# A change to a kernel

A Trainium2 kernel in raw Bass. Each change is traced through the code before it is run; then its result is given, and at the end why.

## The inputs

From the reference program:

~~~python
D_MODEL = 1024
BATCH = 1
SEQ = 256
DEPTH = 2
N_MIXERS = 2
N_RWKV = (DEPTH + N_MIXERS - 1) // N_MIXERS
N_NSA = DEPTH // N_MIXERS
N_VRES = N_RWKV - 1
NORM_EPS = 1e-6
MLP_HIDDEN = 4 * D_MODEL
RWKV_HEAD_DIM = 64
RWKV_HEADS = D_MODEL // RWKV_HEAD_DIM
RWKV_GN_EPS = 64e-5
LORA_DECAY = max(32, int(round(1.8 * D_MODEL ** 0.5 / 32)) * 32)
LORA_ICLR = max(32, int(round(1.8 * D_MODEL ** 0.5 / 32)) * 32)
LORA_VRES = max(32, int(round(1.3 * D_MODEL ** 0.5 / 32)) * 32)
LORA_GATE = max(32, int(round(0.6 * D_MODEL ** 0.8 / 32)) * 32)
NSA_HEAD_DIM = 64
NSA_HEADS = D_MODEL // NSA_HEAD_DIM
NSA_KV_HEADS = NSA_HEADS // 4
NSA_GROUP = NSA_HEADS // NSA_KV_HEADS
CMP_BLOCK = 32
CMP_STRIDE = 16
CMP_HIDDEN = 2 * NSA_HEAD_DIM
SLC_BLOCK = 64
N_SELECT = 16
WINDOW = 512
Q_BLOCK = 64
SEL_BIG = 1e9
NSA_Q_COLS = NSA_HEADS * NSA_HEAD_DIM
NSA_KV_COLS = NSA_KV_HEADS * NSA_HEAD_DIM
NSA_IN_COLS = NSA_Q_COLS + 6 * NSA_KV_COLS + 3 * NSA_HEADS
~~~

The reference program's inputs, by name, type and shape:

~~~text
x: float32 [1, 256, 1024]
mix_norm: float32 [2, 1024]
mlp_norm: float32 [2, 1024]
mlp_w1: float32 [2, 1024, 4096]
mlp_w2: float32 [2, 4096, 1024]
rwkv_mu: float32 [1, 6, 1024]
rwkv_w_in: float32 [1, 1024, 3072]
rwkv_w0: float32 [1, 1024]
rwkv_w1: float32 [1, 1024, 64]
rwkv_w2: float32 [1, 64, 1024]
rwkv_a0: float32 [1, 1024]
rwkv_a1: float32 [1, 1024, 64]
rwkv_a2: float32 [1, 64, 1024]
rwkv_v0: float32 [0, 1024]
rwkv_v1: float32 [0, 1024, 32]
rwkv_v2: float32 [0, 32, 1024]
rwkv_g1: float32 [1, 1024, 160]
rwkv_g2: float32 [1, 160, 1024]
rwkv_k_k: float32 [1, 1024]
rwkv_k_a: float32 [1, 1024]
rwkv_r_k: float32 [1, 16, 64]
rwkv_ln_w: float32 [1, 1024]
rwkv_ln_b: float32 [1, 1024]
rwkv_w_out: float32 [1, 1024, 1024]
nsa_w_in: float32 [1, 1024, 2608]
nsa_cmp_pe: float32 [1, 2, 32, 64]
nsa_cmp_w1: float32 [1, 2, 2048, 128]
nsa_cmp_w2: float32 [1, 2, 128, 64]
nsa_q_norm: float32 [1, 64]
nsa_k_norm: float32 [1, 3, 64]
nsa_w_out: float32 [1, 1024, 1024]
~~~

## The kernel

This version passes the check below. Parts that the changes do not touch are left out, as marked.

~~~python
import math
from contextlib import ExitStack
import concourse.bass as bass
import numpy as np
from concourse import mybir
P = 128
D = 1024
T = 256
FT = D // P
TT = T // P
HID = 4 * D
HT = HID // P
HD = 64
H = D // HD
# ... lines 15 to 20 stand in the diff
CB, CS = 32, 16
NB = T // CS - 1
NQ, NKV = D, HKV * HD
NG = 3 * H
EPS, GN_EPS = 1e-6, 64e-5
# ... lines 26 to 28 left out
FLOOR = -1e25
SLOPES = [2.0 ** (-8.0 * (h + 1) / H) for h in range(H)]
UE = 1024
RING = 4
GW = 256
# ... lines 34 to 53 stand in the diff
    dist = []
    for q in range(TT):
        d = (q * P + i)[:, None] - np.arange((q + 1) * P)[None, :]
        dist.append(np.where(d >= 0, d, FAR))
    cols["dist"] = np.concatenate(dist, 1)
    end = np.arange(16) * CS + CB - 1
    adc = np.empty((P, TT, H, 16))
    for q in range(TT):
        d = (q * P + i)[:, None] - end[None, :]
        d = np.where((d >= 0) & (np.arange(16) < NB)[None, :], d, FAR)
        for h in range(H):
            adc[:, q, h] = -SLOPES[h] * d
    cols["adc"] = adc.reshape(P, -1)
    cols["unit"] = np.eye(P)
    cols["shift"] = np.eye(P, k=1) - np.eye(P)
    cols["last"] = (i[:, None] == P - 1) & (np.arange(2)[None, :] == 0)
    at, off = {}, 0
    for n, v in cols.items():
        at[n] = (off, v.shape[1])
        off += v.shape[1]
    return np.concatenate([np.asarray(v, np.float32) for v in cols.values()], 1), at
# ... lines 75 to 82 stand in the diff
CONST_N = _o
def rwkv_nsa_trunk(nc, t, out):
    f32, r32 = mybir.dt.float32, mybir.dt.float32r
    ALU = mybir.AluOpType
    ACT = mybir.ActivationFunctionType
# ... lines 88 to 91 left out
    def place(name, shape, off=None, dt=f32):
        size = 4 * int(np.prod(shape[1:]))
        if off is None:
            off = base[0]
            base[0] = (off + size + 63) // 64 * 64
        return nc.alloc_sbuf_tensor_at(name, shape, dt, offset=off)
# ... lines 98 to 110 left out
    off = lambda n, b=0: blk + n * BLK + b
# ... lines 112 to 124 left out
    R, K, V = (place(n, [P, FT, T], off(4 + i)) for i, n in enumerate("RKV"))
# ... lines 126 to 139 left out
    sq2 = place("sq2", [P, FT, T], off(15))
    E1 = place("E1", [P, FT, T], off(15))
    E2 = CSm
    E3 = Sg
    kkr = place("kkr", [P, 2, C], misc + 4224)
    AR = place("AR", [P, FT, NCH, 2, C], off(7))
    BK = place("BK", [P, FT, NCH, 2, C], off(9))
# ... lines 147 to 162 stand in the diff
    XS = [place(f"XS{n}", [P, FT // 2, 2, C], misc + 128 + 2048 * n) for n in range(2)]
    STt = [place(f"STt{n}", [P, FT // 2, C], roots + 1024 * n) for n in range(2)]
    ST = [[place(f"ST{n}{b}", [P, FT // 2, C], misc + 4224 + 2048 * n + 1024 * b) for b in range(2)] for n in range(2)]
    spread = place("spread", [P, D], misc + 8320)
# ... lines 167 to 177 left out
    cw2 = place("cw2", [P, 2, 2, HD], off(14))
    gw = place("gw", [P, FT, NG], off(14, 1024))
    perow = place("perow", [2 * CB, 2, HD], off(14, 2560))
# ... lines 181 to 197 left out
    nrq = place("nrq", [P, TT, H], misc + 4224 + 128)
    qsl = place("qsl", [P, TT, 4], misc + 4224 + 256)
    slp = place("slp", [P, 4], misc + 4224 + 384)
    rqT = place("rqT", [H, T], misc + 5248)
    kct = place("kct", [P, 2, T], off(5, 4096))
    vblk = place("vblk", [P, HKV, 4 * HD], off(7))
    Sc = place("Sc", [P, TT, H, 32], off(8))
    PcT = place("PcT", [P, TT, HKV, P], off(8, 4096))
    csm = place("csm", [P, 4, TT, H], off(7, 4096))
# ... lines 207 to 213 left out
    ps = ctx.enter_context(nc.psum_tensor("ps", [P, 8, 512], f32))
    def cc(name, p0=0, p1=P):
        o, w = CONST_AT[name]
        return cst[p0:p1, o:o + w]
# ... lines 218 to 241 left out
    G0, EV0, n, ev = {}, {}, 0, {"act": 0, "dve": 0}
# ... lines 243 to 253 left out
    def sem(name):
        if name not in sems:
            sems[name] = ctx.enter_context(nc.semaphore(name))
        return sems[name]
    with ctx:
# ... lines 259 to 262 left out
        ev_act = sem("ev_act")
# ... lines 264 to 266 left out
        def _(sp):
# ... lines 268 to 271 left out
            def load(u, src):
                s = u % RING if isinstance(u, int) else None
                dst = raw[:, s, :].rearrange("p (k n) -> p k n", n=GW)
                if u >= RING:
                    sp.wait_ge(lo_ready, u - RING + 1)
                sp.dma_start(dst, src).then_inc(raw_in[s], 16)
# ... lines 278 to 299 left out
            def compress_piece(n):
                cs = sem("cmp_in")
                if n == 0:
                    sp.wait_ge(ev_dve, EV0["o0"] + 4)
                if n < 4:
                    a, b = n // 2, n % 2
                    src = t["nsa_cmp_w1"][0].rearrange("b (a l d) m -> a d b l m", a=2, l=CB // 2)[a]
                    sp.dma_start(cw1[64 * a:64 * a + 64, b, :, :], src[:, b, :, :]).then_inc(cs, 16)
# ... lines 308 to 340 left out
        def _(pe):
# ... lines 342 to 401 left out
            def hsel(k):
# ... lines 403 to 466 left out
            quarter_sums(6, lambda k: sq2[:, k, :], range(FT)).then_inc(sem("kk_pe"), 1)
            def between_v(g):
# ... lines 469 to 475 left out
                if g == 2:
                    pe.wait_ge(sem("rk"), 1)
                    pe.wait_ge(sem("kkn_used"), 1)
                    for j in range(4):
                        last = mm(ps[:, 4 + j, :], cc("pair"), t11[:, 2 * j:2 * j + 2, :], start=True, stop=True)
                    last.then_inc(sem("kk_pe"), 1)
            def b_k(c):
                b = 4 + 2 * (c % 2)
                for k in range(FT):
                    last = nc.tensor.transpose(ps[:, b + k // 4, (k % 4) * P:(k % 4 + 1) * P],
                                               BK[:, k, c, :, :], cc("ident"))
                last.then_inc(sem("bkT"), 1)
            def after_v(u):
                if u == 6:
                    pe.wait_ge(sem("bk_ready"), 2)
                    pe.wait_ge(sem("rk_copied"), 1)
# ... lines 492 to 506 stand in the diff
                for n in range(0, 8, 2):
                    k = half * FT // 2 + n // 2
                    if half:
                        pe.wait_ge(sem("g_masked"), n + 2)
                    for c in range(NCH):
                        for e in range(2):
# ... lines 513 to 593 stand in the diff
            def hk(half):
                for k_ in range(FT // 2):
                    for e in range(2):
                        k = half * FT // 2 + k_
                        yield k_, k, e, 2 * k_ + e, slice((2 * k + e) * HD, (2 * k + e + 1) * HD)
            def gn_mean(c):
# ... lines 600 to 603 left out
                mm(ps[:, 6, :], cc("center"), AR[:, :, c, 1, :], start=True, stop=True).then_inc(sem("mean_pe"), 1)
            def gn_var(c):
                pe.wait_ge(sem("y_sq"), c + 1)
                for k in range(FT):
                    last = mm(ps[0:H, 7, 0:C], hsel(k), YQ[:, k, :], start=(k == 0), stop=(k == FT - 1))
# ... lines 609 to 614 left out
            def xs_values(c):
                for half in range(2):
# ... lines 617 to 620 left out
                    for k_, k, e, hd, cols in hk(half):
                        last = mm(ps[at(e), 3 * half, k_ * C:(k_ + 1) * C], Gs[half][:, hd, c, 0:C], UV[:, c, cols],
# ... lines 623 to 625 left out
            def xs_state(c):
                for half in range(2):
                    pe.wait_ge(sem(f"st_ready{half}"), c)
                    for k_, k, e, hd, cols in hk(half):
                        last = mm(ps[at(e), 3 * half, k_ * C:(k_ + 1) * C], AR[at(e), k, c, 0, :],
                                  ST[half][(c - 1) % 2][at(e), k_, :], start=False, stop=True, skip_group_check=True)
# ... lines 632 to 684 left out
            def mlp_pe(n1, n2, hi, lo, x, i_norm):
# ... lines 686 to 692 left out
                with pe.Fori(1, 8) as i:
                    for g in range(2):
                        pe.wait_ge(ev_dve, i * 2 + (EV0[n1] + g - 1))
# ... lines 696 to 698 left out
                done = 0 if n1 == "a1" else 16
                with pe.Fori(0, 2) as i:
                    for g in range(2):
                        pe.wait_ge(ev_dve, i * 2 + (EV0[n2] + g - 1))
                        for j in range(8):
                            if g == 0:
                                pe.wait_ge(sem("hid_ready"), done + 2 * j + 2)
# ... lines 706 to 727 left out
            def between_q(g):
# ... lines 729 to 744 left out
                if g == 2:
                    pe.wait_ge(sem("kd_ready"), 4)
                    pe.wait_ge(sem("hid_rows"), 1)
                    nc.tensor.transpose(ps[:, 7, 0:P], ht[:, :], cc("ident")).then_inc(sem("rows_T"), 1)
# ... lines 749 to 756 left out
            def values(j):
                bank = 6 + j // 2
# ... lines 759 to 796 left out
            def weighted(n):
                j, q, b = items[n]
                g = n // 2
                bank = 6 + g % 2
# ... lines 801 to 820 left out
                    last = nc.tensor.transpose(ps[:, 7, j * P:(j + 1) * P], Sc[:, q, 4 * j:4 * j + 4, :], cc("ident"))
# ... lines 822 to 824 left out
            mm(ps[:, 4, 0:HKV * 16], cc("pair"), gu[:, 0, :], start=True, stop=True).then_inc(sem("nsa_pe"), 1)
# ... lines 826 to 836 left out
                last = nc.tensor.transpose(ps[0:H, 4, q * P:(q + 1) * P], nrq[:, q, :], cc("ident"))
# ... lines 838 to 863 left out
                    last = nc.tensor.transpose(ps[:, 5, q * T + n * P:q * T + (n + 1) * P], kct[:, n, q * P:(q + 1) * P], cc("ident"))
# ... lines 865 to 868 left out
            for n in range(1, len(items)):
# ... lines 870 to 878 left out
                if n == 1:
                    pe.wait_ge(ev_act, EV0["vv"] + 1)
                weighted(n - 1)
                if n == 1:
                    pe.wait_ge(ev_act, EV0["vv"] + 2)
# ... lines 884 to 889 left out
            for q in range(TT):
                for k in range(FT):
                    if q == 0 and k % 2 == 0:
                        pe.wait_ge(ev_dve, EV0["b2"] + k // 2 + 1)
# ... lines 894 to 897 left out
        def _(act):
# ... lines 899 to 906 left out
            def split(u):
# ... lines 908 to 911 left out
                A(whi[:, s, :], raw[:, s, :], ACT.Copy).then_inc(hi_ready, 1)
# ... lines 913 to 915 left out
            def evac8(name, dst, after_first=None):
                for g in range(4):
                    act.wait_ge(unit_used, U0[name] + 2 * g + 2)
                    A(dst[:, 2 * g:2 * g + 2, :], ps[:, 2 * (g % 2):2 * (g % 2) + 2, 0:T], ACT.Copy).then_inc(ev_act, 1)
# ... lines 920 to 931 left out
            def gain_upper(i, name, res, m):
                act.wait_ge(ev_dve, EV0[res] + m + 1)
                for k in (2 * m, 2 * m + 1):
                    A(xh[0][:, k, :], h[:, k, :], ACT.Copy, scale=pv(name, k)).then_inc(sem("xh_part"), 1)
# ... lines 936 to 944 left out
            def upper(x, b, n):
                act.wait_ge(sem("mix_ready"), MIX0[x] + n + 1)
                A(xh[b][:, 2 * n:2 * n + 2, :], mixd[b][:, 2 * n:2 * n + 2, :], ACT.Copy).then_inc(sem("xh_ready"), 1)
# ... lines 948 to 964 left out
            def evac_of(name, dst, g):
                act.wait_ge(unit_used, U0[name] + 2 * g + 2)
                A(dst[:, 2 * g:2 * g + 2, :], ps[:, 2 * (g % 2):2 * (g % 2) + 2, 0:T], ACT.Copy).then_inc(ev_act, 1)
# ... lines 968 to 983 left out
            A(hwa[LD:LD + LI, :], ps[LD:LD + LI, 6, 0:T], ACT.Copy).then_inc(sem("lora_act"), 1)
            ahead(U0["k"] + 1)
            for n in range(4):
                upper("v", 0, n)
# ... lines 988 to 1005 left out
            A(sq2[:, :, :], KK[:, :, :], ACT.Square).then_inc(sem("kksq"), 1)
# ... lines 1007 to 1013 left out
            evac_of("v", V, 0)
            ahead(U0["v"])
            ahead(U0["v"] + 1)
            for g in range(4):
                act.wait_ge(sem("up_pe"), FT + g + 1)
                b = 4 + 2 * (g % 2)
                A(Gt[:, 2 * g:2 * g + 2, :], ps[:, b:b + 2, 0:T], ACT.Copy).then_inc(sem("up_out"), 1)
# ... lines 1021 to 1023 left out
            A(E2[:, :, :], CSm[:, :, :], ACT.Exp, scale=DECAY).then_inc(sem("e2_ready"), 1)
            evac_of("v", V, 1)
            ahead(U0["v"] + 2)
            A(E3[:, :, :], Sg[:, :, :], ACT.Exp, scale=-DECAY).then_inc(sem("e3_ready"), 1)
            ahead(U0["v"] + 3)
# ... lines 1029 to 1061 stand in the diff
                act.wait_ge(sem("mean_pe"), c + 1)
                A(YQ[:, :, :], quarter(ps[:, 6, :]), ACT.Square).then_inc(sem("y_sq"), 1)
                if c:
                    act.wait_ge(sem("y_scaled"), c)
                A(YC[:, :, :], quarter(ps[:, 6, :]), ACT.Copy).then_inc(sem("yc"), 1)
            def gn_sqrt(c):
                act.wait_ge(sem("var_pe"), c + 1)
                A(rst[:, C:2 * C], ps[0:H, 7, 0:C], ACT.Sqrt, bias=tiny[0:H, 1:2], scale=1.0 / HD).then_inc(sem("y_std"), 1)
            def gn_upper(c):
# ... lines 1071 to 1074 left out
                A(yh[:, :, c * C:(c + 1) * C], YF[c % 2][:, :, :], ACT.Copy).then_inc(sem("yh_ready"), 1)
            for c in range(NCH):
                for half in range(2):
# ... lines 1078 to 1080 left out
                    A(XS[half][0:HD, :, 0, :], quarter(ps[0:HD, 3 * half, 0:GW]), ACT.Copy).then_inc(sem(f"x_even{half}"), 1)
# ... lines 1082 to 1084 left out
                A(UV[0:HD, c, 0:512], ps[0:HD, 1, :], ACT.Copy).then_inc(sem("u_sb0"), 1)
# ... lines 1086 to 1088 left out
                for half in range(2):
                    act.wait_ge(sem(f"y_pe{half}"), c + 1)
                    A(AR[:, half * 4:half * 4 + 4, c, 1, :], quarter(ps[:, 3 * half + 2, 0:GW]), ACT.Copy)\
# ... lines 1092 to 1105 left out
            def mlp_act(n1, n2, i_norm, base_, after):
                def split_of(i, gg, j):
# ... lines 1108 to 1110 left out
                    A(whi[:, 2 * gg + j, :], raw[:, 2 * gg + j, :], ACT.Copy).then_inc(hi_ready, 1)
                def square(i, gg):
                    act.wait_ge(ev_dve, i * 2 + (EV0[n1] + gg + 1))
# ... lines 1114 to 1144 left out
            act.wait_ge(ev_dve, EV0["ks"] + 2)
# ... lines 1146 to 1152 left out
            A(qkr[:, 2, :], ps[:, 7, 0:C], ACT.Sqrt, bias=tiny[:, 0:1], scale=1.0 / HD).then_inc(sem("k_root"), 1)
            act.wait_ge(sem("gelu_in"), 1)
            A(gt[:, :], gt[:, :], ACT.Sigmoid, scale=GELU_A).then_inc(sem("gelu_sig"), 1)
            def square_q(half):
                part = slice(4 * half, 4 * half + 4)
                act.wait_ge(ev_dve, EV0["q"] + 2 * half + 2)
# ... lines 1159 to 1161 left out
            for b in range(2):
                for e in range(2):
                    act.wait_ge(sem("kd_ready"), 2 * b + e + 1)
                    own, other = (slice(HD * x, HD * x + HD) for x in (e, 1 - e))
                    view = kd[:, b, :, :].rearrange("p (m a) t -> p m a t", a=2)
                    A(view[other, :, e, :], view[own, :, e, :], ACT.Copy).then_inc(sem("kd_copied"), 1)
# ... lines 1168 to 1174 left out
            for a in range(4):
                o = vblk[32 * a:32 * a + 32, :, a * HD:(a + 1) * HD]
                i_ = ps[32 * a:32 * a + 32, 5, 128:128 + HKV * HD].rearrange("p (j n) -> p j n", n=HD)
                A(o, i_, ACT.Copy).then_inc(sem("vblk_r"), 1)
            act.wait_ge(sem("nsa_pe"), NSA_PE["kc"])
            A(gu[:, 1, :], ps[:, 4, 0:HKV * 16], ACT.Sqrt, bias=tiny[:, 0:1], scale=1.0 / HD).then_inc(sem("kcrs"), 1)
# ... lines 1181 to 1184 left out
            A(rqT[:, :], ps[0:H, 4, 0:T], ACT.Copy, scale=-1.0).then_inc(sem("rqT_ready"), 1)
            def values(b):
# ... lines 1187 to 1190 left out
                A(vt[:, b, 1, :], ps[:, 6 + b, GW:2 * GW], ACT.Copy, scale=ri[:, T + 1:T + 2]).then_inc(ev_act, 1)
            def compressed_copy(q):
                act.wait_ge(sem("nsa_pe"), NSA_PE[f"pct{q}"])
                A(PcT[:, q, :, :].rearrange("p j n -> p (j n)"), ps[:, 7, :], ACT.Copy).then_inc(sem("pct_r"), 1)
# ... lines 1195 to 1206 left out
            def pt_copy(n):
# ... lines 1208 to 1211 left out
                A(PT[:, n % 2, :, 0:q + 1, :].rearrange("p i s t -> p s i t"),
                  ps[:, 4:5 + q, :].rearrange("p s (i t) -> p s i t", t=P), ACT.Copy).then_inc(sem("pt_read"), 1)
            def out_upper(g):
                j, q = g // 2, g % 2
                act.wait_ge(sem("pv_pe"), 2 * g + 2)
                A(xh[1][:, 2 * j:2 * j + 2, q * P:(q + 1) * P], ps[:, 6 + g % 2, 0:2 * P].rearrange("p (m t) -> p m t", t=P),
                  ACT.Copy).then_inc(sem("att_upper"), 1)
            for n in range(len(items) + 2):
# ... lines 1220 to 1223 left out
                if n == 1:
                    act.wait_ge(sem("nsa_pe"), NSA_PE["kct"])
                    A(kct[:, :, :], ps[:, 5, :].rearrange("p (n t) -> p n t", t=T), ACT.Copy).then_inc(sem("kct_copied"), 1)
# ... lines 1227 to 1249 left out
        def _(dve):
# ... lines 1251 to 1267 left out
            v.memset(tiny[:, 3:4], HD * EPS).then_inc(sem("eps_set"), 1)
# ... lines 1269 to 1282 left out
            def lower(x, b, n):
# ... lines 1284 to 1287 left out
            def add_residual(res, g):
                v.tensor_tensor(h[:, 2 * g:2 * g + 2, :], h[:, 2 * g:2 * g + 2, :],
                                ps[:, 2 * (g % 2):2 * (g % 2) + 2, 0:T], ALU.add).then_inc(ev_dve, 1)
# ... lines 1291 to 1355 left out
            dve.wait_ge(ev_act, EV0["k"] + 4)
# ... lines 1357 to 1360 left out
                step(v.tensor_tensor_scan(CSm[:, k, :], cc("chunk"), Sg[:, k, :], 0.0, ALU.mult, ALU.add))
# ... lines 1362 to 1373 left out
            step(v.scalar_tensor_tensor(K[:, :, :], t11[:, :, :], 1.0, K[:, :, :], ALU.add, ALU.mult))
# ... lines 1375 to 1384 left out
            step(v.tensor_tensor(arv(AR, 1), ch(R), ch(E1), ALU.mult))
            step(v.tensor_copy(PC[:, :, :], E1[:, :, :].rearrange("p k (c n) -> p k c n", n=C)[:, :, :, C - 1]))
            dve.wait_ge(sem("e2_ready"), 1)
            step(v.tensor_tensor(arv(BK, 1), ch(K), ch(E2), ALU.mult))
# ... lines 1389 to 1391 left out
            dve.sem_inc(sem("ar_ready"), 1)
# ... lines 1393 to 1400 left out
            v.tensor_tensor(arv(BK, 0), ch(Ai), ch(E2), ALU.mult).then_inc(sem("bk_ready"), 1)
            dve.wait_ge(sem("e3_ready"), 1)
            step(v.scalar_tensor_tensor(arv(AR, 0), ch(KK), -1.0, ch(E3), ALU.mult, ALU.mult))
            settle()
# ... lines 1405 to 1468 stand in the diff
                dve.wait_ge(sem("y_std"), c + 1)
                v.reciprocal(rst[:, 0:C], rst[:, C:2 * C]).then_inc(sem("y_rstd"), 1)
            def gn_scale(c):
                dve.wait_ge(sem("rstd_pe"), c + 1)
# ... lines 1473 to 1478 left out
            for c in range(NCH):
                for half in range(2):
# ... lines 1481 to 1483 left out
                    v.tensor_copy(XS[half][HD:P, :, 1, :], ps[HD:P, 3 * half, 0:GW].rearrange("p (k n) -> p k n", n=C))\
# ... lines 1485 to 1488 left out
                v.tensor_copy(UV[0:HD, c, 512:1024], ps[0:HD, 4, :]).then_inc(sem("u_sb1"), 1)
                if c < NCH - 1:
                    for half in range(2):
                        dve.wait_ge(sem(f"s_pe{half}"), c + 1)
                        s_in = ps[:, 3 * half, 0:GW].rearrange("p (k n) -> p k n", n=C)
                        pc = PC[:, half * 4:half * 4 + 4, c:c + 1].broadcast_to([P, FT // 2, C])
                        if c:
                            step(v.tensor_tensor(STt[half][:, :, :], s_in, ST[half][(c - 1) % 2][:, :, :], ALU.add))
# ... lines 1497 to 1505 left out
            def late(c):
                return YF[c % 2][:, :, :], slice(c * C, (c + 1) * C)
# ... lines 1508 to 1517 left out
            v.tensor_tensor(y, y, t11[:, :, tok], ALU.add).then_inc(sem("y_last"), 1)
# ... lines 1519 to 1529 left out
            v.tensor_tensor(y, y, t11[:, :, tok], ALU.add).then_inc(sem("y_last"), 1)
            late_lower(NCH - 1)
            def residual(name, i, gain, x):
                for g in range(4):
                    dve.wait_ge(unit_used, U0[name] + 2 * g + 2)
                    dve.wait_ge(ev_dve, EV0[name] + g)
# ... lines 1536 to 1548 left out
            def mlp_dve(n1, n2, base_, after):
                def turn(i, gg):
# ... lines 1551 to 1553 left out
                    dve.wait_ge(ev_dve, i * 2 + (EV0[n1] + gg + 1))
# ... lines 1555 to 1565 left out
                for g in range(4):
# ... lines 1567 to 1573 left out
                    dve.wait_ge(ev_dve, EV0[n2] + g)
# ... lines 1575 to 1584 left out
            def scaled(name, g, dst):
                dve.wait_ge(unit_used, U0[name] + 2 * g + 2)
                v.tensor_tensor(dst, ps[:, 2 * (g % 2):2 * (g % 2) + 2, 0:T], normal(2), ALU.mult).then_inc(ev_dve, 1)
# ... lines 1588 to 1605 left out
            dve.wait_ge(ev_dve, EV0["kc"] + 2)
            for b in range(2):
                for j in range(HKV):
                    e, m = j % 2, j // 2
                    for half in range(2):
                        src = kv[HD * e:HD * e + HD, b, m, CS * half:CS * half + CS * NB].rearrange("p (n l) -> p l n", l=CS)
# ... lines 1612 to 1636 left out
            for b in range(2):
                for e in range(2):
                    src = slice(HD * e, HD * e + HD)
# ... lines 1640 to 1732 left out
            def coefficient(n):
                j, q, b = items[n]
                hs = slice(4 * j, 4 * j + 4)
# ... lines 1736 to 1740 left out
            def out_lower(g):
                j, q = g // 2, g % 2
                part = (slice(None), slice(2 * j, 2 * j + 2), slice(q * P, (q + 1) * P))
# ... lines 1744 to 1770 left out
            mlp_dve("b1", "b2", 16, None)
        @block.gpsimd
        def _(pool):
            g = nc.gpsimd
# ... lines 1775 to 1796 stand in the diff
            g.memset(UV[0:HD, :, :], 0.0).then_inc(sem("u_zero"), 1)
            def wide(name):
                return par[:, pcol[name]:pcol[name] + FT].unsqueeze(2).broadcast_to([P, FT, T])
            fold = sem("gate_folded")
            g.tensor_tensor(t11[:, :, :], t11[:, :, :], wide("ln_b"), ALU.add).then_inc(fold, 1)
# ... lines 1802 to 1806 left out
            for c in range(NCH - 2):
                pool.wait_ge(sem("y_scaled"), c + 1)
                tok = slice(c * C, (c + 1) * C)
# ... lines 1810 to 1812 left out
                g.tensor_tensor(y, y, t11[:, :, tok], ALU.add).then_inc(sem("y_gated"), 1)
# ... lines 1814 to 1821 left out
            for n, (q, b) in enumerate([(q, b) for _ in range(HKV) for q in range(TT) for b in range(2)]):
# ... lines 1823 to 1826 left out
                g.tensor_tensor(x, x, cof[:, q, b, 4 * j:4 * j + 4].unsqueeze(2).broadcast_to([P, 4, w]), ALU.mult)\
# ... lines 1828 to 1831 left out
_VECTORS = ["mix_norm", "mlp_norm", "rwkv_mu", "rwkv_w0", "rwkv_a0", "rwkv_k_k", "rwkv_k_a", "rwkv_r_k", "rwkv_ln_w", "rwkv_ln_b"]
_HEAD_VECTORS = ["nsa_q_norm", "nsa_k_norm"]
def kernel(**inputs):
# ... lines 1835 to 1842 left out
    rows = [np.asarray(inputs[name]).reshape(-1, P) for name in _VECTORS]
    rows += [np.tile(np.asarray(inputs[name]).reshape(-1, HD), (1, 2)) for name in _HEAD_VECTORS]
# ... lines 1845 to 1847 left out
    consts, at = constants()
    assert at == CONST_AT and consts.shape[1] == CONST_N
    arrays["in_consts"] = consts
    aps["consts"] = nc.dram_tensor("in_consts", consts.shape, mybir.dt.float32, kind="ExternalInput").ap()
# ... lines 1852 to 1859 left out
~~~

## The check

Each version is built for the chip and then run in the instruction-level simulator with its race detector on. The run must end, and the outputs must be finite and agree with the reference within bounds. A version can fail by a data race, a semaphore race, a deadlock, NaN or inf, wrong values, a read of memory that it has not written, or a refusal by the build. The simulator fills memory that was never written with NaN and refuses most reads of bytes that still belong to an earlier tile.

## Change 1, to the kernel above

~~~diff
--- before.py
+++ after.py
@@ -15,6 +15,7 @@
 C = 64
 NCH = T // C
 SUB = 16
+Q = 32
 LD, LI, LG = 64, 64, 160
 HKV = 4
 GRP = H // HKV
@@ -34,20 +35,20 @@
 def constants():
     i = np.arange(P)
     s = (i % C)[:, None]
-    t = np.arange(C)[None, :]
-    same = (s // SUB) == (t // SUB)
-    same32 = (s // (2 * SUB)) == (t // (2 * SUB))
     tt = np.arange(C)[None, :]
+    r = (i % Q)[:, None]
+    j = np.arange(Q)[None, :]
+    same = (r // SUB) == (j // SUB)
     cols = {
         "ident": np.eye(P),
         "mean": np.full((P, P), 1.0 / D),
         "pair": (i[:, None] // HD) == (i[None, :] // HD),
         "center": np.eye(P) - ((i[:, None] // HD) == (i[None, :] // HD)) / HD,
         "gmask": np.concatenate([s < tt, s <= tt], 1),
-        "lmask16": (s > t) & same,
-        "lmask32": (s > t) & ~same & same32,
-        "lmask64": (s > t) & ~same32,
-        "eye64": s == t,
+        "lmask16": (r > j) & same,
+        "umask16": (r < j) & same,
+        "lmask32": (r > j) & ~same,
+        "eye32": r == j,
         "hsel": np.arange(3 * H - 2)[None, :] == (H - 2 + i // HD)[:, None],
         "chunk": np.broadcast_to(np.arange(T)[None, :] % C != 0, (P, T)),
     }
@@ -75,8 +76,8 @@
 CONST_AT = {}
 CONST_N = 0
 _o = 0
-for _n, _w in (("ident", P), ("mean", P), ("pair", P), ("center", P), ("gmask", 2 * C), ("lmask16", C), ("lmask32", C),
-               ("lmask64", C), ("eye64", C), ("hsel", 3 * H - 2), ("chunk", T),
+for _n, _w in (("ident", P), ("mean", P), ("pair", P), ("center", P), ("gmask", 2 * C), ("lmask16", Q), ("umask16", Q),
+               ("lmask32", Q), ("eye32", Q), ("hsel", 3 * H - 2), ("chunk", T),
                ("dist", P * TT * (TT + 1) // 2), ("adc", TT * H * 16), ("unit", P), ("shift", P), ("last", 2)):
     CONST_AT[_n] = (_o, _w)
     _o += _w
@@ -147,16 +148,17 @@
     UV = place("UV", [P, NCH, D], off(4))
     BKT = place("BKT", [P, NCH, D], off(0))
     Gs = [place(f"Gs{n}", [P, FT, NCH, 2 * C], off([14, 12][n])) for n in range(2)]
-    NP_ = 8
-    NPAIR = FT * NCH // NP_ // 2
-    DP = [place(f"DP{n}", [P, NP_, 2, C], off(12 + n)) for n in range(2)]
-    LT = [place(f"LT{n}", [P, NP_, C], off(12 + n, 4096)) for n in range(2)]
-    E32 = [place(f"E32{n}", [P, NP_, C], off(14 + n)) for n in range(2)]
-    E64 = [place(f"E64{n}", [P, NP_, C], off(14 + n, 4096)) for n in range(2)]
-    INV = {"L": 1, "sq1": 2, "sq2": 3, "add2": 4, "sq3": 5, "add3": 6, "add4": 7, "m32a": 8, "m32b": 9,
-           "m64a": 10, "m64b": 11}
-    NINV, NDVE, NACT, NPOOL = 11, 13, 5, 2
-    Lr = [place(f"Lr{n}", [P, NP_, C], off(6, 2048 * n)) for n in range(2)]
+    NP_ = FT * NCH // 2
+    DP = [place(f"DP{n}", [P, 2, NP_, Q], off(12 + n)) for n in range(2)]
+    LT = [place(f"LT{n}", [P, NP_, Q], off(12 + n, 4096)) for n in range(2)]
+    E32 = [place(f"E32{n}", [P, NP_, Q], off(14 + n)) for n in range(2)]
+    Lr = [place(f"Lr{n}", [P, NP_, Q], off(14 + n, 2048)) for n in range(2)]
+    F64 = [place(f"F64{n}", [P, NP_, Q], off(14 + n, 4096)) for n in range(2)]
+    INV = {"L": 1, "U": 2, "F": 3, "sq1": 4, "sq2": 5, "add2": 6, "sq3": 7, "add3": 8, "add4": 9, "m32a": 10, "m32b": 11,
+           "m64a": 12, "m64b": 13}
+    INV_ACT = {"L": 1, "F": 2, "sq1": 3, "sq2": 4, "m32a": 5, "own": 7, "m64a": 8, "m64b": 9}
+    INV_DVE = {"lower": 1, "upper": 2, "first": 3, "sq1T": 4, "sq2T": 5, "add2": 6, "sq3T": 7, "add3": 8, "add4": 9, "add4T": 10,
+               "m32b": 11, "m32bT": 12, "own": 14, "m64b": 15}
     Rinv = place("Rinv", [P, FT * NCH, C], off(3))
     PC = place("PC", [P, FT, NCH], misc)
     rst = place("rst", [H, 2 * C], off(1, 6144))
@@ -492,15 +494,6 @@
                     b_k(0)
                     b_k(1)
             linear8("v", xh[0], xl[0], "v", between_v, after_unit=after_v)
-            pe.wait_ge(ev_act, EV0["v"] + 4)
-            for q in range(TT):
-                for k in range(FT):
-                    last = nc.tensor.transpose(ps[:, 2 * q + k // 4, (k % 4) * P:(k % 4 + 1) * P],
-                                               V[:, k, q * P:(q + 1) * P], cc("ident"))
-                last.then_inc(sem("vT"), 1)
-            pe.wait_ge(sem("bkt_act"), 1)
-            b_k(2)
-            pe.wait_ge(sem("ar_ready"), 2)
             def at(e):
                 return slice(HD * e, HD * e + HD)
             def g_products(half):
@@ -513,81 +506,98 @@
                             last = mm(ps[:, n + e, c * P:(c + 1) * P], BK[at(e), k, c, :, :], AR[at(e), k, c, :, :],
                                       start=True, stop=True)
                     last.then_inc(sem("g_done"), 1)
-            def inv_bank(s, pair, name):
-                return 4 * s + (NINV * pair + INV[name] - 1) % 4
-            def lower_products(s, pair):
-                p0 = (2 * pair + s) * NP_
-                bank = inv_bank(s, pair, "L")
+            def inv_bank(s, name):
+                return 4 * (1 - s) + (INV[name] + 2 * s - 1) % 4
+            def quad(n):
+                return slice(Q * n, Q * n + Q)
+            def inv_inputs(s, name):
+                bank = inv_bank(s, name)
                 for p in range(NP_):
-                    k, c = (p0 + p) // NCH, p % NCH
+                    k, c = (s * NP_ + p) // NCH, p % NCH
                     for e in range(2):
-                        last = mm(ps[at(e), bank, p * C:(p + 1) * C], AR[at(e), k, c, 0, :], BK[at(e), k, c, 0, :],
-                                  start=True, stop=True)
+                        a, b = AR[at(e), k, c, 0, :], BK[at(e), k, c, 0, :]
+                        if name == "F":
+                            last = mm(ps[quad(2 * e + 1), bank, p * Q:(p + 1) * Q], a[:, quad(1)], b[:, quad(0)], start=True, stop=True)
+                            continue
+                        for r in range(2):
+                            lhs, rhs = (a, b) if name == "L" else (b, a)
+                            last = mm(ps[quad(2 * e + r), bank, p * Q:(p + 1) * Q], lhs[:, quad(r)], rhs[:, quad(r)],
+                                      start=True, stop=True)
                 last.then_inc(sem(f"inv_pe{s}"), 1)
-            def times(s, pair, name, lhs, which):
-                bank = inv_bank(s, pair, name)
+            def times(s, name, lhs, which, moves=((0, 0), (1, 1), (2, 2), (3, 3))):
+                bank = inv_bank(s, name)
                 for p in range(NP_):
-                    for e in range(2):
-                        last = mm(ps[at(e), bank, p * C:(p + 1) * C], lhs[s][at(e), p, :], DP[s][at(e), p, which, :],
+                    for n, m in moves:
+                        last = mm(ps[quad(m), bank, p * Q:(p + 1) * Q], lhs[s][quad(n), p, :], DP[s][quad(n), which, p, :],
                                   start=True, stop=True)
                 last.then_inc(sem(f"inv_pe{s}"), 1)
             def idle_products(bank, count):
                 for n in range(count):
                     mm(ps[:, bank, 0:T], cc("ident"), cc("chunk"), start=True, stop=True)
+            def dve_did(s, name):
+                pe.wait_ge(sem(f"inv_dve{s}"), INV_DVE[name])
+            def act_did(s, name):
+                pe.wait_ge(sem(f"inv_act{s}"), INV_ACT[name])
+            pe.wait_ge(sem("ar_ready"), 2)
+            pe.wait_ge(sem("bkt_act"), 1)
+            pe.wait_ge(sem("bkt_dve"), 1)
+            for name in ("L", "U", "F"):
+                inv_inputs(0, name)
+            pe.wait_ge(ev_act, EV0["v"] + 4)
+            for q in range(TT):
+                for k in range(FT):
+                    last = nc.tensor.transpose(ps[:, 2 * q + k // 4, (k % 4) * P:(k % 4 + 1) * P],
+                                               V[:, k, q * P:(q + 1) * P], cc("ident"))
+                last.then_inc(sem("vT"), 1)
+            dve_did(0, "upper")
+            times(0, "sq1", LT, 0)
+            pe.wait_ge(sem("v_copied"), 2)
+            for k in range(FT):
+                last = nc.tensor.transpose(ps[:, k // 4, (k % 4) * P:(k % 4 + 1) * P], BK[:, k, 2, :, :], cc("ident"))
+            last.then_inc(sem("bkT"), 1)
+            pe.wait_ge(sem("bkt_dve"), 3)
+            inv_inputs(1, "L")
+            inv_inputs(1, "U")
+            pe.wait_ge(sem("bkt_act"), 2)
+            inv_inputs(1, "F")
             both = range(2)
-            for pair in range(NPAIR):
-                def dve_did(s, n):
-                    pe.wait_ge(sem(f"inv_dve{s}"), NDVE * pair + n)
-                def act_did(s, n):
-                    pe.wait_ge(sem(f"inv_act{s}"), NACT * pair + n)
-                def pool_did(s, n):
-                    pe.wait_ge(sem(f"inv_pool{s}"), NPOOL * pair + n)
-                for s in both:
-                    if pair:
-                        act_did(s, 0)
-                    elif s == 0:
-                        pe.wait_ge(sem("v_copied"), 2)
-                    else:
-                        pe.wait_ge(sem("bkt_act"), 2)
-                        pe.wait_ge(sem("bkt_dve"), 3)
-                    lower_products(s, pair)
-                for s in both:
-                    idle_products(inv_bank(s, pair, "sq1"), 4)
-                    dve_did(s, 3)
-                    times(s, pair, "sq1", LT, 0)
-                for s in both:
-                    act_did(s, 2)
-                    dve_did(s, 4)
-                    times(s, pair, "sq2", LT, 0)
-                    times(s, pair, "add2", LT, 1)
-                for s in both:
-                    act_did(s, 3)
-                    dve_did(s, 5)
-                    times(s, pair, "sq3", LT, 0)
-                    dve_did(s, 6)
-                    times(s, pair, "add3", LT, 1)
-                for s in both:
-                    dve_did(s, 8)
-                    times(s, pair, "add4", LT, 1)
-                for s in both:
-                    dve_did(s, 9)
-                    pool_did(s, 1)
-                    times(s, pair, "m32a", E32, 1)
-                for s in both:
-                    act_did(s, 4)
-                    dve_did(s, 10)
-                    times(s, pair, "m32b", LT, 0)
-                for s in both:
-                    dve_did(s, 11)
-                    pool_did(s, 2)
-                    times(s, pair, "m64a", E64, 1)
-                for s in both:
-                    act_did(s, 5)
-                    dve_did(s, 12)
-                    times(s, pair, "m64b", LT, 0)
-            idle_products(inv_bank(0, NPAIR - 1, "m64a"), 5)
-            for s in range(2):
-                pe.wait_ge(sem(f"inv_dve{s}"), NDVE * NPAIR)
+            for s in both:
+                if s:
+                    dve_did(s, "upper")
+                    times(s, "sq1", LT, 0)
+                act_did(s, "sq1")
+                dve_did(s, "sq1T")
+                times(s, "sq2", LT, 0)
+                times(s, "add2", LT, 1)
+            for s in both:
+                act_did(s, "sq2")
+                dve_did(s, "sq2T")
+                times(s, "sq3", LT, 0)
+                dve_did(s, "add2")
+                times(s, "add3", LT, 1)
+            for s in both:
+                dve_did(s, "add3")
+                times(s, "add4", LT, 1)
+            for s in both:
+                dve_did(s, "add4")
+                pe.wait_ge(sem(f"inv_pool{s}"), 1)
+                times(s, "m32a", E32, 1)
+            for s in both:
+                act_did(s, "m32a")
+                dve_did(s, "add4T")
+                times(s, "m32b", LT, 0)
+            for s in both:
+                dve_did(s, "m32b")
+                times(s, "m64a", F64, 1, ((1, 0), (3, 2)))
+            for s in both:
+                act_did(s, "m64a")
+                dve_did(s, "m32bT")
+                times(s, "m64b", LT, 0, ((0, 0), (2, 2)))
+            idle_products(inv_bank(1, "m64a"), 4)
+            for s in both:
+                act_did(s, "m64b")
+                dve_did(s, "m64b")
+            pe.wait_ge(sem("rinv_zero"), 2)
             g_products(0)
             g_products(1)
             pe.wait_ge(sem("u_zero"), 1)
@@ -1029,33 +1039,44 @@
             evac_of("v", V, 2)
             act.wait_ge(sem("kk_pe"), KK_PE["rk_sum"])
             A(t11[:, :, :].rearrange("p (b k) t -> p b (k t)", b=4), ps[:, 4:8, :], ACT.Copy).then_inc(sem("rk_copied"), 1)
-            def bkt_copy(c):
+            def bkt_copy(c, bank):
                 act.wait_ge(sem("bkT"), c + 1)
-                A(BKT[:, c, :].rearrange("p (b n) -> p b n", b=2), ps[:, 4:6, :], ACT.Copy).then_inc(sem("bkt_act"), 1)
+                A(BKT[:, c, :].rearrange("p (b n) -> p b n", b=2), ps[:, bank:bank + 2, :], ACT.Copy).then_inc(sem("bkt_act"), 1)
+            def inv_copy(s, name, dst, rows=slice(0, P)):
+                act.wait_ge(sem(f"inv_pe{s}"), INV[name])
+                bank = 4 * (1 - s) + (INV[name] + 2 * s - 1) % 4
+                A(dst, ps[rows, bank, :].rearrange("p (k n) -> p k n", n=Q), ACT.Copy).then_inc(sem(f"inv_act{s}"), 1)
             act.wait_ge(sem("ar_ready"), 2)
             act.wait_ge(sem("bk_ready"), 2)
-            bkt_copy(0)
+            bkt_copy(0, 4)
             evac_of("v", V, 3)
+            act.wait_ge(sem("inv_dve0"), INV_DVE["lower"])
+            inv_copy(0, "L", Lr[0][:, :, :])
+            inv_copy(0, "F", F64[0][:, :, :])
             act.wait_ge(sem("rk_done"), 1)
             act.wait_ge(sem("vT"), 1)
             for c in range(2):
                 A(UV[HD:P, c, :].rearrange("p (b n) -> p b n", b=2), ps[HD * c:HD * c + HD, 0:2, :],
                   ACT.Copy).then_inc(sem("v_copied"), 1)
-            bkt_copy(2)
-            def inv_copy(s, pair, name, dst):
-                act.wait_ge(sem(f"inv_pe{s}"), NINV * pair + INV[name])
-                bank = 4 * s + (NINV * pair + INV[name] - 1) % 4
-                A(dst, ps[:, bank, :].rearrange("p (k n) -> p k n", n=C), ACT.Copy).then_inc(sem(f"inv_act{s}"), 1)
-            for pair in range(NPAIR):
+            inv_copy(0, "sq1", DP[0][:, 0, :, :])
+            bkt_copy(2, 0)
+            act.wait_ge(sem("inv_dve1"), INV_DVE["lower"])
+            inv_copy(1, "L", Lr[1][:, :, :])
+            inv_copy(1, "F", F64[1][:, :, :])
+            inv_copy(1, "sq1", DP[1][:, 0, :, :])
+            for name in ("sq2", "m32a"):
                 for s in range(2):
-                    if pair:
-                        act.wait_ge(sem(f"inv_pool{s}"), NPOOL * pair)
-                    else:
-                        act.wait_ge(sem("bonus"), 1)
-                    inv_copy(s, pair, "L", Lr[s][:, :, :])
-                for name in ("sq1", "sq2", "m32a", "m64a"):
-                    for s in range(2):
-                        inv_copy(s, pair, name, DP[s][:, :, 0, :])
+                    inv_copy(s, name, DP[s][:, 0, :, :])
+            for s in range(2):
+                act.wait_ge(sem(f"inv_dve{s}"), INV_DVE["m32b"])
+                pairs_ = slice(s * NP_, (s + 1) * NP_)
+                for e in range(2):
+                    rows = slice(HD * e, HD * e + Q)
+                    A(Rinv[rows, pairs_, 0:Q], DP[s][rows, 1, :, :], ACT.Copy).then_inc(sem(f"inv_act{s}"), 1)
+                inv_copy(s, "m64a", DP[s][:, 0, :, :])
+            for s in range(2):
+                inv_copy(s, "m64b", Rinv[0:Q, s * NP_:(s + 1) * NP_, Q:C], slice(0, Q))
+            act.wait_ge(sem("bonus"), 1)
             def quarter(src):
                 return src.rearrange("p (k n) -> p k n", n=C)
             def gn_square(c):
@@ -1405,64 +1426,71 @@
             dve.sem_inc(sem("ar_ready"), 1)
             dve.wait_ge(sem("bkT"), 2)
             v.tensor_copy(BKT[:, 1, :].rearrange("p (b n) -> p b n", b=2), ps[:, 6:8, :]).then_inc(sem("bkt_dve"), 1)
+            def inv_out(s, name, rows=slice(0, P)):
+                dve.wait_ge(sem(f"inv_pe{s}"), INV[name])
+                bank = 4 * (1 - s) + (INV[name] + 2 * s - 1) % 4
+                return ps[rows, bank, :].rearrange("p (k n) -> p k n", n=Q)
+            def each(name):
+                return cc(name).unsqueeze(1).broadcast_to([P, NP_, Q])
+            def after(s, name):
+                dve.wait_ge(sem(f"inv_dve{s}"), INV_DVE[name])
+            def after_act(s, name):
+                dve.wait_ge(sem(f"inv_act{s}"), INV_ACT[name])
+            def inv_first(s):
+                done, power, prod = sem(f"inv_dve{s}"), DP[s][:, 0, :, :], DP[s][:, 1, :, :]
+                v.tensor_tensor(LT[s][:, :, :], inv_out(s, "L"), each("lmask16"), ALU.mult).then_inc(done, 1)
+                v.tensor_tensor(power, inv_out(s, "U"), each("umask16"), ALU.mult).then_inc(done, 1)
+                after(s, "upper")
+                v.tensor_tensor(prod, power, each("eye32"), ALU.add).then_inc(done, 1)
+            def add_to_product(s, name):
+                v.tensor_tensor(DP[s][:, 1, :, :], DP[s][:, 1, :, :], inv_out(s, name), ALU.add).then_inc(sem(f"inv_dve{s}"), 1)
+            def turn_over(s, src):
+                v.transpose(LT[s][:, :, :], src).then_inc(sem(f"inv_dve{s}"), 1)
+            inv_first(0)
             dve.wait_ge(sem("vT"), 2)
             for n in range(2):
                 v.tensor_copy(UV[HD:P, 2 + n, :].rearrange("p (b n) -> p b n", b=2),
                               ps[HD * n:HD * n + HD, 2:4, :]).then_inc(sem("bkt_dve"), 1)
+            after_act(0, "sq1")
+            turn_over(0, DP[0][:, 0, :, :])
+            inv_first(1)
+            after_act(1, "sq1")
+            turn_over(1, DP[1][:, 0, :, :])
+            for s in range(2):
+                dve.wait_ge(sem(f"inv_pe{s}"), INV["add2"])
+                after_act(s, "sq2")
+                turn_over(s, DP[s][:, 0, :, :])
+                after(s, "first")
+                add_to_product(s, "add2")
+            for s in range(2):
+                dve.wait_ge(sem(f"inv_pe{s}"), INV["add3"])
+                turn_over(s, inv_out(s, "sq3"))
+                after(s, "add2")
+                add_to_product(s, "add3")
+            for s in range(2):
+                after(s, "add3")
+                add_to_product(s, "add4")
+                after(s, "add4")
+                turn_over(s, DP[s][:, 1, :, :])
+            for s in range(2):
+                add_to_product(s, "m32b")
+                after(s, "m32b")
+                turn_over(s, DP[s][:, 1, :, :])
+                for e in range(2):
+                    rows = slice(HD * e + Q, HD * e + 2 * Q)
+                    v.tensor_copy(Rinv[rows, s * NP_:(s + 1) * NP_, Q:C], DP[s][rows, 1, :, :]).then_inc(sem(f"inv_dve{s}"), 1)
+            for s in range(2):
+                rows = slice(HD, HD + Q)
+                v.tensor_copy(Rinv[rows, s * NP_:(s + 1) * NP_, Q:C], inv_out(s, "m64b", rows)).then_inc(sem(f"inv_dve{s}"), 1)
             def mask_g(half):
                 for n in range(8):
                     dve.wait_ge(sem("g_done"), 4 * half + n // 2 + 1)
                     if n == 0 and half == 0:
                         for s in range(2):
-                            dve.wait_ge(sem(f"inv_pool{s}"), NPOOL * NPAIR)
+                            dve.wait_ge(sem(f"inv_pool{s}"), 1)
                     v.tensor_tensor(Gs[half][:, n, :, :], ps[:, n, :].rearrange("p (c n) -> p c n", c=NCH),
                                     cc("gmask").unsqueeze(1).broadcast_to([P, NCH, 2 * C]), ALU.mult)\
                         .then_inc(sem("g_masked"), 1)
-            def inv_out(s, pair, name):
-                dve.wait_ge(sem(f"inv_pe{s}"), NINV * pair + INV[name])
-                bank = 4 * s + (NINV * pair + INV[name] - 1) % 4
-                return ps[:, bank, :].rearrange("p (k n) -> p k n", n=C)
-            for pair in range(NPAIR):
-                def after(s, n):
-                    dve.wait_ge(sem(f"inv_dve{s}"), NDVE * pair + n)
-                def after_act(s, n):
-                    dve.wait_ge(sem(f"inv_act{s}"), NACT * pair + n)
-                def add_to_product(s, dst, name):
-                    v.tensor_tensor(dst, DP[s][:, :, 1, :], inv_out(s, pair, name), ALU.add).then_inc(sem(f"inv_dve{s}"), 1)
-                def turn_over(s, src):
-                    v.transpose(LT[s][:, :, :], src).then_inc(sem(f"inv_dve{s}"), 1)
-                for s in range(2):
-                    done, power, prod = sem(f"inv_dve{s}"), DP[s][:, :, 0, :], DP[s][:, :, 1, :]
-                    after_act(s, 1)
-                    v.tensor_tensor(LT[s][:, :, :], Lr[s][:, :, :], cc("lmask16").unsqueeze(1).broadcast_to([P, NP_, C]),
-                                    ALU.mult).then_inc(done, 1)
-                    after(s, 1)
-                    v.transpose(power, LT[s][:, :, :]).then_inc(done, 1)
-                    after(s, 2)
-                    v.tensor_tensor(prod, power, cc("eye64").unsqueeze(1).broadcast_to([P, NP_, C]), ALU.add).then_inc(done, 1)
-                for s in range(2):
-                    after_act(s, 2)
-                    turn_over(s, DP[s][:, :, 0, :])
-                for s in range(2):
-                    after_act(s, 3)
-                    dve.wait_ge(sem(f"inv_pe{s}"), NINV * pair + INV["add2"])
-                    turn_over(s, DP[s][:, :, 0, :])
-                    add_to_product(s, DP[s][:, :, 1, :], "add2")
-                for s in range(2):
-                    dve.wait_ge(sem(f"inv_pe{s}"), NINV * pair + INV["add3"])
-                    turn_over(s, inv_out(s, pair, "sq3"))
-                    add_to_product(s, DP[s][:, :, 1, :], "add3")
-                for s in range(2):
-                    add_to_product(s, DP[s][:, :, 1, :], "add4")
-                    after(s, 9)
-                    turn_over(s, DP[s][:, :, 1, :])
-                for s in range(2):
-                    add_to_product(s, DP[s][:, :, 1, :], "m32b")
-                    after(s, 11)
-                    turn_over(s, DP[s][:, :, 1, :])
-                for s in range(2):
-                    p0 = (2 * pair + s) * NP_
-                    add_to_product(s, Rinv[:, p0:p0 + NP_, :], "m64b")
             mask_g(0)
             mask_g(1)
             def gn_rstd(c):
@@ -1775,22 +1803,19 @@
             g.memset(lup_g1[:, :], 0.0).then_inc(sem("g_zero"), 1)
             g.memset(hg1[:, :], 0.0).then_inc(sem("g_zero"), 1)
             pool.wait_ge(sem("bk_ready"), 2)
+            pool.wait_ge(sem("ar_ready"), 2)
+            for e in range(2):
+                g.memset(Rinv[HD * e + Q:HD * e + 2 * Q, :, 0:Q], 0.0).then_inc(sem("rinv_zero"), 1)
+            pool.wait_ge(sem("rinv_zero"), 2)
             pool.wait_ge(sem("rk_copied"), 1)
             pool.wait_ge(ev_act, EV0["v"] + 4)
             g.tensor_tensor(t11[:, :, :], t11[:, :, :], V[:, :, :], ALU.mult).then_inc(sem("bonus"), 1)
             pool.wait_ge(sem("bonus"), 1)
-            pool.wait_ge(sem("ar_ready"), 2)
-            for pair in range(NPAIR):
-                for s in range(2):
-                    pool.wait_ge(sem(f"inv_act{s}"), NACT * pair + 1)
-                    if pair:
-                        pool.wait_ge(sem(f"inv_pe{s}"), NINV * pair)
-                    for dst, name in ((E32[s], "lmask32"), (E64[s], "lmask64")):
-                        g.tensor_tensor(dst[:, :, :], Lr[s][:, :, :], cc(name).unsqueeze(1).broadcast_to([P, NP_, C]), ALU.mult)\
-                            .then_inc(sem(f"inv_pool{s}"), 1)
+            for s in range(2):
+                pool.wait_ge(sem(f"inv_act{s}"), INV_ACT["L"])
+                g.tensor_tensor(E32[s][:, :, :], Lr[s][:, :, :], cc("lmask32").unsqueeze(1).broadcast_to([P, NP_, Q]), ALU.mult)\
+                    .then_inc(sem(f"inv_pool{s}"), 1)
             pool.wait_ge(sem("rk_done"), 1)
-            for s in range(2):
-                pool.wait_ge(sem(f"inv_pool{s}"), NPOOL * NPAIR)
             for half in range(2):
                 g.memset(XS[half][:, :, :, :], 0.0).then_inc(sem("zeroed"), 1)
             pool.wait_ge(sem("zeroed"), 2)
~~~

### Trace

1. Hunks in order:
 - Constants: `Q = 32`; masks become 32 wide (`lmask16`, `umask16`, `lmask32`, `eye32`), `lmask64` and `eye64` go, and `CONST_AT` widths follow.
 - Placement: `NP_` = 8*4//2 = 16. `DP` is [P,2,16,32], `LT`, `E32`, `Lr`, `F64` are [P,16,32], in blocks 12 to 15. `INV` gains `U` and `F` and new counts; `INV_ACT` and `INV_DVE` are new.
 - PE: the V transposes move after `inv_inputs(0, ...)`, products become 32x32, waits go by name.
 - ACT: `bkt_copy` takes a bank; `inv_copy` writes `Lr`, `F64`, `DP` and parts of `Rinv`.
 - DVE: `inv_first`, `turn_over`, `add_to_product`, `Rinv` parts; `mask_g` waits `inv_pool` 1.
 - Pool: `Rinv` zeros with `rinv_zero`; one `E32` product per stream.

2. Space. `DP` is 2*16*32*4 = 4096 bytes and `LT` 2048 at 4096. `E32`, `Lr` and `F64` are 2048 each at 0, 2048 and 4096, end 6144. These are disjoint. A product fills 16*32 = 512 fp32 columns, one bank.

3. Banks. From `4 * (1 - s) + (INV[name] + 2 * s - 1) % 4`:
 - s=0: L4 U5 F6 sq1 7 sq2 4 add2 5 sq3 6 add3 7 add4 4 m32a 5 m32b 6 m64a 7 m64b 4.
 - s=1: L2 U3 F0 sq1 1 sq2 2 add2 3 sq3 0 add3 1 add4 2 m32a 3 m32b 0 m64a 1 m64b 2.
 Both engines use the same formula as PE.

4. Do the first stream products land on unread banks? Banks 4,5 hold chunk 0 of BK and 6,7 chunk 1. PE waits `bkt_act` 1 and `bkt_dve` 1 before `inv_inputs(0, ...)`. V transposes into 0 to 3 wait `EV0["v"] + 4`. The third BK transpose uses 0,1 after `v_copied` 2; L and U of s=1 use 2,3 after `bkt_dve` 3; F uses 0 after `bkt_act` 2. Each reuse has its wait.

5. Counts. ACT s=0: L1, F2, sq1 3, sq2 4, m32a 5, two own copies 6 and 7, m64a 8, m64b 9, as `INV_ACT`. DVE: lower 1, upper 2, first 3, sq1T 4, sq2T 5, add2 6, sq3T 7, add3 8, add4 9, add4T 10, m32b 11, m32bT 12, own 13 and 14, m64b 15, as `INV_DVE`. No threshold is out of reach.

6. Is there a cycle at the start? ACT waits `inv_dve0` 1, which DVE gives after `inv_pe0` 1. DVE finishes `inv_first(0)`, waits `vT` 2, copies, then waits `inv_act0` 3. ACT reaches that after `vT` 1 and `inv_pe0` 4; PE gives 4 after `inv_dve0` 2. `inv_first(1)` needs `inv_pe1` 1, behind `v_copied` 2 and `bkt_dve` 3, both already given. ACT's `bkt_copy(2, 0)` needs `bkT` 3, given before. The chain runs through. `rk_done` is incremented in a left-out line.

7. ACT and DVE on one bank: for L, ACT waits `INV_DVE["lower"]` before its own read of bank 4, so it does not overlap DVE's. U is read by DVE alone in bank 5, F by ACT alone in bank 6. `m64b(0)` is read by ACT on partitions 0-31 and by DVE on 64-95 of bank 4. The Trainium skill's PSUM page says different quadrants of one bank may be accessed together, so this closes.

8. Who reads `DP[0][:, 0]` before ACT overwrites it with sq1? DVE's third operation does: `v.tensor_tensor(prod, power, each("eye32"), ALU.add)`, count 3 ("first"). PE's sq1 now waits `dve_did(0, "upper")`, count 2; the old code waited `dve_did(s, 3)`. Count 2 comes from the write of `power`, before the read by "first" need have begun.

9. Follow ACT to `inv_copy(0, "sq1", DP[0][:, 0, :, :])`. It has waited `inv_dve0` 1, `inv_pe0` 1 and 3, `rk_done`, `vT` 1 and then `inv_pe0` 4. Could one of these carry DVE count 3?
 - `inv_pe0` 4 follows PE's wait for 2 only.
 - `vT` 1 follows `ev_act`, from ACT.
 - `rk_done` must come from elsewhere: no changed DVE line increments it, and a later DVE line would stand behind `after_act(0, "sq1")`, which waits for ACT.
 `bkt_dve` 2 and 3 do lie after "first" on DVE, but PE waits for 3 only after sq1, and ACT's sq1 copy does not depend on it. DVE's read of `power` and ACT's write of the same 2048 bytes per partition have no order.

10. Stream 1 is alike: PE waits `dve_did(1, "upper")`, runs sq1, and ACT writes `DP[1][:, 0]` on `inv_pe1` 4. The earlier waits in that loop, `act_did(0, "sq1")` and `dve_did(0, "sq1T")`, stand before `inv_first(1)` on DVE, so they do not cover its "first" either. By duration, sq1 is 64 matmuls with an issue floor near 25 ns, so the values probably survive; a happens-before detector does not take duration as order.

11. Does the later part add anything? `turn_over` rewrites `LT` after ACT's sq1, so after PE's reads. add2 reads `prod` after sq1T 4, past "first". `LT` for m32b waits add4T. m64a waits m32b 11, and `F64` is covered by ACT counts already waited. `m64b` waits m32bT 12. `idle_products` in bank 1 comes after `act_did(1, "m64a")`. These are ordered.

12. Algebra: `F` = L[1,0] sits on quadrants 1 and 3; m64a gives F^T times the lower block's transposed inverse on 0 and 2, and m64b multiplies by the upper block's. `Rinv` gets both diagonals, that corner and zeros in the other. All four parts are written before `g_products`: `rinv_zero` 2, ACT 9 and DVE 15 are waited. Operands start at 0, 32, 64 or 96.

13. `Rinv` zeros now come earlier, after `ar_ready` 2. Other tenants of block 3 stand in left-out lines and cannot be judged. `Lr` has left block 6, so dropping ACT's wait on `bonus` before it exposes no V bytes.

14. Weighing: counts, banks and progress close. The weakened wait from 3 to 2 leaves DVE's read of `power` unordered with ACT's sq1 write, in both streams and on every schedule as a missing order. The forecast is a data race on `DP[0][:, 0]`, reported first.

Verdict before the run: it fails with a data race (chance of passing: 22 in 100).

### Result

The version failed with a data race.

~~~text
RaceCondition: Single-core race (core 0)
WRITE(DP0_99) without proper synchronization with prior op READ(DP0_99) which is DVE instruction #131, but this WRITE is only synchronized with DVE instructions through #130.
Prior Instruction I-7661 : DVE TensorTensor wait:S[inv_dve0]>=2 out=[dt.float32@DP0_99_set+512:[[1024, 128], [1, 512]]] in=[dt.float32@DP0_99_set:[[1024, 128], [1, 512]], dt.float32@cst_53_set+736:[[1966, 128], [0, 16], [1, 32]]] op=AluOpType.add  update:S[inv_dve0]++1
Current Instruction I-6540 : ACT Activation wait:S[inv_pe0]>=4 out=[dt.float32@DP0_99_set:[[1024, 128], [1, 512]]] in=[dt.float32@ps_set+3584:[[4096, 128], [1, 512]], 0, 1, 0] func=ActivationFunctionType.Copy  update:S[inv_act0]++1
~~~

## Trying a fix

Steps 8 and 9 found it. The WRITE is ACT's sq1 copy on `inv_pe0` 4, the READ is DVE's "first" add on `inv_dve0` 2; "through #130" is the `power` write. PE's sq1 has to wait for "first"; step 10 names the same slip in stream 1.

~~~diff
--- before.py
+++ after.py
@@ -550,5 +550,5 @@
                                                V[:, k, q * P:(q + 1) * P], cc("ident"))
                 last.then_inc(sem("vT"), 1)
-            dve_did(0, "upper")
+            dve_did(0, "first")
             times(0, "sq1", LT, 0)
             pe.wait_ge(sem("v_copied"), 2)
@@ -564,5 +564,5 @@
             for s in both:
                 if s:
-                    dve_did(s, "upper")
+                    dve_did(s, "first")
                     times(s, "sq1", LT, 0)
                 act_did(s, "sq1")
~~~

With PE's sq1 behind `inv_dve` 3, the increment to `inv_pe` 4 carries DVE's read of `power` to ACT's copy in both streams. `inv_first` reaches 3 with nothing from sq1, so no cycle arises, and no count or byte of space changes. The remaining risk is a fault the first race hid, most likely an earlier tenant of blocks 3 and 12 to 15 in left-out lines. A pass is likelier than not. Chance of passing: 77 in 100.

The patched version passed the check.

The run confirms that waiting for "first" closes the reported race and that the forecast's risk of a hidden fault did not show; the patched version was not run on a chip. The patch cures the fault but gives up the overlap of PE's sq1 with DVE's "first". A wait of ACT for `inv_dve` 3 of the same stream before each sq1 copy would keep it. The try's remark that `inv_first` reaches 3 with nothing from sq1 holds for stream 0. In stream 1 `inv_first(1)` stands behind `after_act(0, "sq1")`, so it needs stream 0's sq1, but nothing from its own, and no cycle arises. The tenants of blocks 3 and 12 to 15 were a guess at left-out lines, and neither hunk was tested alone.

## Why change 1 failed

The rule comes from the message and the code: a write needs a wait chain that covers the prior read by another engine. By the Trainium skill's architecture overview, engines run in parallel and only semaphores order them. In the earlier kernel `dve_did(s, 3)` before sq1 covered this read for ACT, through PE. On a chip, sq1's 64 matmuls probably outlast the DVE read, but nothing guarantees it; not run.

The trace in hindsight. Step 8 found the wait lowered from 3 to 2, and step 9 showed that no other wait of ACT carries DVE's count 3. One step is loosely false: step 13 says the `Rinv` zeros now come earlier, but no printed line of the earlier kernel zeroed `Rinv`, whose blocks were written whole by the `m64b` addition; the diff adds the zeros. The verdict does not rest on it. The banks of step 3, the counts of step 5 and the 64 matmuls of step 10 recount the same.

Step 10 named the same gap in stream 1. The message does not report it; the patched version closes it with PE's wait for "first" in that stream.

Steps 6 and 13 rested partly on left-out lines, about `rk_done` and other tenants of block 3. The patched version keeps both arrangements, so they cause no deadlock or race in the simulator; that settles nothing about the chip.

To carry over. When a consumer's wait is moved earlier, from a count after the last read of a buffer to the count of its write, check each later overwriter that relied on that wait indirectly, and find the chain that carries the reader's completion to it, by the reader's own increment or by one that is ordered after it.
